# A change to a kernel

A Trainium2 kernel in Tile. Each change is traced through the code before it is run; then its result is given, and at the end why.

## The inputs

From the reference program:

~~~python
D_MODEL = 4096
BATCH = 1
SEQ = 256
DEPTH = 1
MIX_WIDTH = D_MODEL
NSA_WIDTH = D_MODEL // 2
GM_WIDTH = D_MODEL // 4
MEM_WIDTH = D_MODEL // 4
DH = 128
N_HEADS_NSA = NSA_WIDTH // DH
HEADS_PER_GROUP = 4
N_KV = N_HEADS_NSA // HEADS_PER_GROUP
KV_WIDTH = N_KV * DH
N_BRANCH = 3
CMP_LEN = 32
CMP_STRIDE = 16
SLC_BLOCK = 64
SLC_RATIO = SLC_BLOCK // CMP_STRIDE
TOP_N = 16
WINDOW = 512
Q_BLOCK = 128
CHUNK = 128
GM_GROUPS = 4
GM_DG = GM_WIDTH // GM_GROUPS
MEM_LEN = 256
MEM_HEADS = 4
MEM_DH = MEM_WIDTH // MEM_HEADS
LN_EPS = 1e-5
SPLIT_SIZES = (NSA_WIDTH,
               KV_WIDTH, KV_WIDTH,
               KV_WIDTH, KV_WIDTH,
               KV_WIDTH, KV_WIDTH,
               N_HEADS_NSA * N_BRANCH,
               NSA_WIDTH,
               GM_WIDTH, GM_WIDTH, GM_WIDTH,
               MEM_WIDTH, MEM_WIDTH)
IN_WIDTH = 2 * NSA_WIDTH + 6 * KV_WIDTH + N_HEADS_NSA * N_BRANCH + 3 * GM_WIDTH + 2 * MEM_WIDTH
_first_inputs = setup_inputs
~~~

The reference program's inputs, by name, type and shape:

~~~text
x: float32 [1, 256, 4096]
mem: float32 [1, 256, 4096]
w_in: float32 [4096, 12336]
w_cmp_k1: float32 [4096, 128]
w_cmp_k2: float32 [128, 128]
w_cmp_v1: float32 [4096, 128]
w_cmp_v2: float32 [128, 128]
pe_cmp_k: float32 [32, 128]
pe_cmp_v: float32 [32, 128]
gm_ln_g: float32 [1024]
gm_ln_b: float32 [1024]
w_spatial: float32 [4, 128, 128]
b_spatial: float32 [4, 128]
w_mem_kv: float32 [4096, 2048]
w_out: float32 [4096, 4096]
ln_g: float32 [4096]
ln_b: float32 [4096]
~~~

## The kernel

This version passes the check below. Parts that the changes do not touch are left out, as marked.

~~~python
import heapq
from contextlib import ExitStack
import concourse.bass as bass
import concourse.tile as tile
from concourse import mybir
from concourse.masks import make_identity
from concourse._compat import with_exitstack
F32 = mybir.dt.float32
F32R = mybir.dt.float32r
AF = mybir.ActivationFunctionType
OP = mybir.AluOpType
AX = mybir.AxisListType
P = 128
D_MODEL = 4096
SEQ = 256
NT = SEQ // P
KT = D_MODEL // P
DH = 128
HEADS = 16
HG = 4
KV = 4
N_CMP = 15
CMP_STRIDE = 16
CMP_LEN = 32
GM_GROUPS = 4
LN_EPS = 1e-5
ALPHA = 2.0 ** 0.25
SCALE = DH ** -0.5
MSCALE = 256 ** -0.5
FAR = 1e30
# ... lines 31 to 34 left out
def slope(h):
    return 2.0 ** (-8.0 * (h + 1) / HEADS)
def bcast_rows(ap, n):
    return bass.AP(tensor=ap.tensor, offset=ap.offset, ap=[[0, P], [1, n]])
@with_exitstack
def decoder_layer(ctx: ExitStack, tc: tile.TileContext, x, mem, w_in, w_cmp_k1, w_cmp_k2, w_cmp_v1,
                  w_cmp_v2, pe_cmp_k, pe_cmp_v, gm_ln_g, gm_ln_b, w_spatial, b_spatial, w_mem_kv,
                  w_out, ln_g, ln_b, out):
    nc = tc.nc
    x2, mem2, out2 = x[0], mem[0], out[0]
    const = ctx.enter_context(tc.tile_pool(name="const", bufs=1))
    pages = ctx.enter_context(tc.tile_pool(name="pages", bufs=18))
    wp = ctx.enter_context(tc.tile_pool(name="wp", bufs=3))
    work = ctx.enter_context(tc.tile_pool(name="work", bufs=2))
    psum = ctx.enter_context(tc.tile_pool(name="psum", bufs=4, space=bass.MemoryType.PSUM))
    ctx.enter_context(tc.manual_schedule())
    def page(dtype, name):
        return pages.tile([P, 2048], dtype, name=name, tag="pg")
    def side_bank(name):
        return psum.tile([P, 512], F32, name=name, tag="sd", bufs=4)
    queue, seq, now = [], [0], [0]
# ... lines 56 to 68 stand in the diff
        while queue and queue[0][0] <= now[0]:
            ready, s, cost, fn = heapq.heappop(queue)
            if cost and spent and spent + cost > BUDGET:
                kept.append((ready, s, cost, fn))
                continue
            spent += cost
            fn()
        for k in kept:
            heapq.heappush(queue, k)
    ident = const.tile([P, P], F32, name="ident")
    make_identity(nc, ident)
    eps = const.tile([P, 1], F32, name="eps")
    nc.gpsimd.memset(eps, LN_EPS)
    dist = const.tile([P, SEQ], F32, name="dist")
    nc.gpsimd.iota(dist, pattern=[[-1, SEQ]], base=P, channel_multiplier=1,
                   allow_small_or_imprecise_dtypes=True)
    nc.gpsimd.affine_select(dist, dist, pattern=[[-1, SEQ]], base=P, channel_multiplier=1,
                            compare_op=OP.is_ge, fill=FAR)
    distc = const.tile([P, NT, N_CMP], F32, name="distc")
    nc.gpsimd.iota(distc, pattern=[[P, NT], [-CMP_STRIDE, N_CMP]], base=1 - CMP_LEN,
                   channel_multiplier=1, allow_small_or_imprecise_dtypes=True)
    nc.gpsimd.affine_select(distc, distc, pattern=[[P, NT], [-CMP_STRIDE, N_CMP]], base=1 - CMP_LEN,
                            channel_multiplier=1, compare_op=OP.is_ge, fill=FAR)
    maskc = const.tile([P, NT, N_CMP], F32, name="maskc")
    nc.gpsimd.memset(maskc, 1.0)
    nc.gpsimd.affine_select(maskc, maskc, pattern=[[P, NT], [-CMP_STRIDE, N_CMP]], base=1 - CMP_LEN,
                            channel_multiplier=1, compare_op=OP.is_ge, fill=0.0)
    alibic = const.tile([P, NT, HEADS, N_CMP], F32, name="alibic")
# ... lines 97 to 102 stand in the diff
    wsT = const.tile([P, GM_GROUPS, P], F32, name="wsT")
    bT = const.tile([P, GM_GROUPS], F32, name="bT")
# ... lines 105 to 121 stand in the diff
            nc.tensor.transpose(ps[:, 32:32 + CMP_LEN], pe[:CMP_LEN, 1, :DH], ident[:CMP_LEN, :CMP_LEN])
            nc.tensor.transpose(ps[:, 64:64 + GM_GROUPS], pe[:GM_GROUPS, 0, DH:2 * DH],
                                ident[:GM_GROUPS, :GM_GROUPS])
            later(lambda: (nc.vector.tensor_copy(peT.rearrange("p a l -> p (a l)"), ps[:, 0:64]),
                           nc.vector.tensor_copy(bT, ps[:, 64:64 + GM_GROUPS])))
        def t2():
            ps = side_bank("ps_ws")
# ... lines 129 to 144 stand in the diff
            for b in range(2):
                for t in range(NT):
                    c = (2 * i + b) * P
                    nc.tensor.transpose(ps[:, b * SEQ + t * P:b * SEQ + (t + 1) * P],
                                        nat[:, t, c:c + P], ident)
            pb = ps.rearrange("p (b t) -> p b t", b=2)
            def evac():
                split_from(pb, pv[:, 2 * i:2 * i + 2, 0, :], pv[:, 2 * i:2 * i + 2, 1, :])
            if steps_between:
                later(evac)
            else:
                evac()
# ... lines 157 to 164 stand in the diff
            self.order, self.done, self.name = order, done, name
            self.acc = None
    chunks = []
    memp = [None] * 8
    xp = [None] * 8
    yp = {}
    def x_op(kt, part, t, src):
        return src[kt // 4][:, ((kt % 4) * 2 + part) * SEQ + t * P:((kt % 4) * 2 + part) * SEQ + (t + 1) * P]
    natural = list(range(KT))
    def add(w, col, width, src, done, name, order=natural):
        chunks.append(Chunk(w, col, width, src, order, done, name))
    def to_nat(c, fn=None, name="nat"):
        t = work.tile([P, NT, 512], F32, name=name, tag="nat")
        for i in range(NT):
            if fn:
                fn(t[:, i, :], c.acc[i], i)
# ... lines 181 to 183 left out
    def nat_to_T(nat, evac, name):
        def half(i):
            ps = side_bank(name)
            for b in range(2):
                for t in range(NT):
                    c = (2 * i + b) * P
                    nc.tensor.transpose(ps[:, b * SEQ + t * P:b * SEQ + (t + 1) * P], nat[:, t, c:c + P], ident)
            later(lambda: evac(i, ps))
# ... lines 192 to 194 left out
    def done_km(j):
        def f(c):
            nat = to_nat(c)
            if j == 0:
                kmT[0] = page(F32, "kmT")
            kv = kmT[0].rearrange("p (b t) -> p b t", b=8)
            nat_to_T(nat, lambda i, ps: nc.vector.tensor_copy(
                kv[:, 4 * j + 2 * i:4 * j + 2 * i + 2, :], ps.rearrange("p (b t) -> p b t", b=2)), "ps_km")
        return f
    def done_vm(j):
        def f(c):
            if j == 0:
                vm[0] = page(F32, "vm")
            v = vm[0].rearrange("p (t n) -> p t n", t=NT)
            for i in range(NT):
                nc.scalar.activation(v[:, i, j * 512:(j + 1) * 512], c.acc[i], AF.Copy)
        return f
    def silu_nat(c, name):
        t = work.tile([P, NT, 512], F32, name=name, tag="nat")
# ... lines 214 to 223 left out
        def f(c):
            if j == 0:
                zmT[0] = page(F32, "zmT").rearrange("p (j b t) -> p j b t", j=2, b=4)
            nat_to_T(silu_nat(c, "zm"), half_T(zmT[0][:, j], "zm"), "ps_zm")
        return f
    def y_page(first, name):
        pg = page(F32R, name)
        yp[first // 4] = pg
        return pg.rearrange("p (b s t) -> p b s t", b=4, s=2)
    def gated(ps, z, dst, lo_dst, name):
        y = work.tile([P, 512], F32, name=name, tag="y")
        nc.vector.tensor_tensor(y.rearrange("p (b t) -> p b t", b=z.shape[1]), ps, z, op=OP.mult)
        yv = y.rearrange("p (b t) -> p b t", b=z.shape[1])
        later(lambda: split_from(yv, dst, lo_dst))
    def done_qm(j):
        def f(c):
            if j == 0:
                qmT[0] = page(F32, "qmT").rearrange("p (j b t) -> p j b t", j=2, b=4)
            def scaled(o, a, i):
                nc.scalar.activation(o, a, AF.Copy, scale=MSCALE)
            nat_to_T(to_nat(c, scaled, "qm"), half_T(qmT[0][:, j], "qm"), "ps_qm")
            later(lambda: mem_attention(j), 4, 0.0)
        return f
    def mem_attention(j):
        kv = kmT[0].rearrange("p (b t) -> p b t", b=8)
        vv = vm[0].rearrange("p (t n) -> p t n", t=NT)
        yv = y_page(24 + 4 * j, f"y_mem{j}")
        prob, pT, ops = {}, {}, []
        def scores(t):
            ps = side_bank("ps_ms")
            for hh in range(2):
                for b in range(2):
                    blk = 2 * hh + b
                    nc.tensor.matmul(ps[:, hh * SEQ:(hh + 1) * SEQ], qmT[0][:, j, blk, t * P:(t + 1) * P],
                                     kv[:, 4 * j + blk, :], start=(b == 0), stop=(b == 1))
            def soft():
# ... lines 260 to 276 stand in the diff
            for m in range(2):
                for t in range(NT):
                    nc.tensor.transpose(ps[:, m * SEQ + t * P:m * SEQ + (t + 1) * P],
                                        prob[t][:, hh * SEQ + m * P:hh * SEQ + (m + 1) * P], ident)
            pt = work.tile([P, 512], F32, name="pTm", tag="pT", bufs=3)
            pT[hh] = pt
            later(lambda: nc.scalar.activation(pt, ps, AF.Copy))
        def pv(hh):
            ps = side_bank("ps_mo")
            for b in range(2):
                for m in range(2):
                    n = ((2 * j + hh) * 2 + b) * P
                    nc.tensor.matmul(ps[:, b * SEQ:(b + 1) * SEQ], vv[:, m, n:n + P],
                                     pT[hh][:, m * SEQ:(m + 1) * SEQ], start=(m == 0), stop=(m == 1))
# ... lines 291 to 296 stand in the diff
            nat = to_nat(c)
            pg = page(F32, f"blk{which}").rearrange("p (a g t) -> p a g t", a=2, g=KV)
            def evac(i, ps):
                for a in range(2):
                    pe = peT[:, which, a * CMP_STRIDE:(a + 1) * CMP_STRIDE]
                    nc.vector.tensor_tensor(
                        pg[:, a, 2 * i:2 * i + 2, :].rearrange("p g (j l) -> p (g j) l", l=CMP_STRIDE),
                        ps.rearrange("p (j l) -> p j l", l=CMP_STRIDE),
                        pe[:, None, :].to_broadcast([P, 32, CMP_STRIDE]), op=OP.add)
            nat_to_T(nat, evac, "ps_c")
            later(lambda: compress(which, pg), 4)
        return f
    def compress(which, pg):
        w1d = (w_cmp_k1, w_cmp_v1)[which]
# ... lines 311 to 328 stand in the diff
            nc.scalar.activation(t[:, 0, :], acc[0][:, :n], AF.Copy)
            nc.vector.tensor_tensor(t[:, 1, :], t[:, 0, :], t[:, 0, :], op=OP.mult)
            nc.vector.tensor_tensor(t[:, 2, :], t[:, 1, :], t[:, 0, :], op=OP.mult)
            nc.vector.scalar_tensor_tensor(t[:, 3, :], t[:, 2, :], GELU_A, t[:, 0, :], op0=OP.mult, op1=OP.add)
            nc.scalar.activation(t[:, 4, :], t[:, 3, :], AF.Tanh, scale=GELU_C)
        def gelu2():
            nc.vector.tensor_scalar(t[:, 1, :], t[:, 4, :], 1.0, 0.5, op0=OP.add, op1=OP.mult)
            nc.vector.tensor_tensor(t[:, 5, :], t[:, 1, :], t[:, 0, :], op=OP.mult)
        def second():
            ps = side_bank("ps_c2")
            if which == 0:
                nc.tensor.matmul(ps[:, :n], w2[:, 0, :], t[:, 5, :], start=True, stop=True)
                later(lambda: nc.vector.tensor_copy(kcT.rearrange("p g j -> p (g j)"), ps[:, :n]))
            else:
                for g in range(KV):
                    nc.tensor.matmul(ps[:N_CMP, g * DH:(g + 1) * DH], t[:, 5, g * N_CMP:(g + 1) * N_CMP],
# ... lines 345 to 350 left out
    kswT, vsw = [None], [None]
    def done_k(br):
        def f(c):
            if br == 0:
                kswT[0] = page(F32, "kswT").rearrange("p (g r t) -> p g r t", g=KV, r=2)
            nat = to_nat(c)
            def evac(i, ps):
                nc.scalar.activation(kswT[0][:, 2 * i:2 * i + 2, br, :], ps.rearrange("p (g t) -> p g t", g=2),
                                     AF.Copy)
            nat_to_T(nat, evac, "ps_k")
        return f
    def done_v(br, lo, hi, src=0):
        def f(c):
            if vsw[0] is None:
                vsw[0] = page(F32, "vsw").rearrange("p (r t n) -> p r t n", r=2, t=NT)
            for i in range(NT):
                nc.scalar.activation(vsw[0][:, br, i, lo:hi], c.acc[i][:, src:src + hi - lo], AF.Copy)
        return f
    def done_vg(c):
        done_v(1, 280, 512)(c)
        for i in range(NT):
            nc.scalar.activation(gates[:, i, :], c.acc[i][:, 232:280], AF.Sigmoid)
    zq = {}
    def done_zn(g):
        def f(c):
            zq[g] = page(F32, f"zq{g}").rearrange("p (a h t) -> p a h t", a=2, h=HG)
            nat_to_T(silu_nat(c, "zn"), half_T(zq[g][:, 0], "zn"), "ps_zn")
        return f
    def done_q(g):
        def f(c):
            def scaled(o, a, i):
                nc.scalar.activation(o, a, AF.Copy, scale=SCALE)
            nat_to_T(to_nat(c, scaled, "q"), half_T(zq[g][:, 1], "q"), "ps_q")
            later(lambda: nsa(g), 4)
        return f
# ... lines 386 to 484 stand in the diff
            if j == 0:
                vraw[0] = page(F32, "vraw").rearrange("p (t n) -> p t n", t=NT)
                gmst[0] = const.tile([P, NT, 2, 6], F32, name="gmst")
            for i in range(NT):
                nc.scalar.activation(vraw[0][:, i, j * 512:(j + 1) * 512], c.acc[i], AF.Copy)
                nc.vector.bn_stats(gmst[0][:, i, j, :], c.acc[i])
            if j == 1:
                gm_norm()
        return f
    def gm_norm():
        gb = [work.tile([P, 2, 512], F32, name=n, tag="nat") for n in ("gmg", "gmb")]
        gv = [t.rearrange("p a n -> p (a n)") for t in gb]
        nc.sync.dma_start(gv[0], bcast_rows(gm_ln_g, 1024))
        nc.sync.dma_start(gv[1], bcast_rows(gm_ln_b, 1024))
        mv = const.tile([P, NT, 4], F32, name="gmmv")
# ... lines 500 to 506 left out
        def norm(i):
# ... lines 508 to 526 left out
        items = [(0, stats), (0, lambda: None), (0, stats2), (0, lambda: norm(0)), (0, lambda: norm(1))]
# ... lines 528 to 531 left out
    def done_zg(j):
        def f(c):
            z = silu_nat(c, "zg")
            for i in range(NT):
                s = svb[0][:, i, j * 512:(j + 1) * 512]
                nc.vector.tensor_tensor(s, s, z[:, i, :], op=OP.mult)
        return f
    def done_u(j):
        def f(c):
            nat = work.tile([P, NT, 512], F32, name="yg", tag="nat")
            for i in range(NT):
                nc.vector.tensor_tensor(nat[:, i, :], c.acc[i], svb[0][:, i, j * 512:(j + 1) * 512], op=OP.mult)
            yv = y_page(16 + 4 * j, f"y_gm{j}")
            def evac(i, ps):
                split_from(ps.rearrange("p (b t) -> p b t", b=2), yv[:, 2 * i:2 * i + 2, 0, :],
# ... lines 547 to 593 stand in the diff
        add(w_mem_kv, 1024 + 512 * j, 512, memp, done_vm(j), f"vm{j}")
    for j in range(2):
        add(w_in, O_ZM + 512 * j, 512, xp, done_zm(j), f"zm{j}")
    for j in range(2):
        add(w_in, O_QM + 512 * j, 512, xp, done_qm(j), f"qm{j}")
    add(w_in, O_KC, 512, xp, done_cmp(0), "kc")
    add(w_in, O_VC, 512, xp, done_cmp(1), "vc")
    add(w_in, O_KS, 512, xp, done_k(0), "ks")
    add(w_in, O_VS, 512, xp, done_v(0, 0, 512), "vs")
    add(w_in, O_KW, 512, xp, done_k(1), "kw")
    add(w_in, O_VW, 280, xp, done_v(1, 0, 280), "vw")
    add(w_in, O_VW + 280, 280, xp, done_vg, "vg")
    for g in range(KV):
        add(w_in, O_ZN + 512 * g, 512, xp, done_zn(g), f"zn{g}")
        add(w_in, O_Q + 512 * g, 512, xp, done_q(g), f"q{g}")
    for j in range(2):
        add(w_in, O_V + 512 * j, 512, xp, done_gv(j), f"gv{j}")
    for j in range(2):
        add(w_in, O_ZG + 512 * j, 512, xp, done_zg(j), f"zg{j}")
    for j in range(2):
        add(w_in, O_U + 512 * j, 512, xp, done_u(j), f"u{j}")
    y_order = list(range(24, 32)) + list(range(0, 16)) + list(range(16, 24))
# ... lines 616 to 674 stand in the diff
        products(i, 1)
        if i < 16 and i % 2 == 0 and i // 2 + 1 < 8:
            g = i // 2 + 1
            memp[g] = page(F32R, f"mem{g}")
            transposed_group(mnat[g], memp[g], "ps_m", False)
        if i == 17:
            build_alibic()
            load_small()
        if c.name == "vm1" and k % 4 == 0:
            g = k // 4
            xp[g] = page(F32R, f"x{g}")
# ... lines 686 to 697 stand in the diff
def kernel(**inputs):
    import numpy as _np
    import concourse.bacc as _bacc
    import concourse.tile as _tile
    from concourse import mybir as _mybir
    from concourse.bass_utils import run_bass_kernel_spmd as _run
    nc = _bacc.Bacc("TRN2", target_bir_lowering=False, num_devices=1, dynamic_dma_scratch_size=1024)
    arrays, args = {}, []
    for name in _INS:
        a = _np.ascontiguousarray(inputs[name])
        arrays[f"in_{name}_dram"] = a
        args.append(nc.dram_tensor(f"in_{name}_dram", a.shape, _mybir.dt.from_np(a.dtype), kind="ExternalInput").ap())
    for i, (shape, dtype) in enumerate(_OUTS):
        dt = _mybir.dt.from_np(_np.dtype(dtype))
        args.append(nc.dram_tensor(f"out_{i}_dram", shape, dt, kind="ExternalOutput").ap())
# ... lines 713 to 716 left out
~~~

## The check

Each version is built for the chip and then run in the instruction-level simulator with its race detector on. The run must end, and the outputs must be finite and agree with the reference within bounds. A version can fail by a data race, a semaphore race, a deadlock, NaN or inf, wrong values, a read of memory that it has not written, or a refusal by the build. The simulator fills memory that was never written with NaN and refuses most reads of bytes that still belong to an earlier tile. Tile gives a tile its slot at its first write; tiles of one tag take their slots in the order in which the code first writes them, while other ready work may be reordered; a deadlock over slots is found when the kernel is built. The race detector takes semaphore waits and drains, with what follows from them, as order. Queue order serves between TensorE's matmuls and transposes, except in the row-tile case below; on another engine it does not order a compute instruction's write after an earlier compute instruction's read, whatever the distance. It also counts as data races, when nothing orders them, two engines on one PSUM bank and 32-partition quadrant, reads included; two matmuls from different row tiles of one tiling mode into one bank and quadrant; and two Pool instructions in which different Q7 cores both read or both write the same 16 partitions, the cores being counted from each operand's start partition. A wait on an engine's compute instruction covers its earlier compute instructions. Most reads of SBUF or PSUM bytes last written under another tensor's name are refused, padding included.

## Change 1, to the kernel above

~~~diff
--- before.py
+++ after.py
@@ -56,13 +56,13 @@
     def later(fn, delay=1, cost=0.0):
         seq[0] += 1
         heapq.heappush(queue, (now[0] + delay, seq[0], cost, fn))
-    def chain(items, delay=1):
-        items = list(items)
+    def chain(items):
+        items = [it if len(it) == 3 else (1,) + it for it in items]
         def go(i):
-            items[i][1]()
+            items[i][2]()
             if i + 1 < len(items):
-                later(lambda: go(i + 1), delay, items[i + 1][0])
-        later(lambda: go(0), delay, items[0][0])
+                later(lambda: go(i + 1), *items[i + 1][:2])
+        later(lambda: go(0), *items[0][:2])
     BUDGET = 1.1
     def run_side():
         spent, kept = 0.0, []
@@ -97,6 +97,10 @@
     def build_alibic():
         for h in range(HEADS):
             nc.vector.tensor_scalar_mul(alibic[:, :, h, :], distc, -slope(h))
+    fst = const.tile([P, NT, 8, 6], F32, name="fst")
+    lnc = const.tile([P, NT, 35], F32R, name="lnc")
+    mv = const.tile([P, NT, 5], F32, name="mv")
+    nc.gpsimd.memset(lnc.bitcast(F32), 1.0)
     gates = const.tile([P, NT, HEADS * 3], F32, name="gates")
     kcT = const.tile([P, KV, N_CMP], F32, name="kcT")
     vcn = const.tile([N_CMP, KV, DH], F32, name="vcn")
@@ -105,17 +109,16 @@
     peT = const.tile([P, 2, CMP_LEN], F32, name="peT")
     w2 = const.tile([P, 2, DH], F32, name="w2")
     def load_small():
-        nc.sync.dma_start(w2[:, 0, :], w_cmp_k2)
-        nc.sync.dma_start(w2[:, 1, :], w_cmp_v2)
         pe = work.tile([P, 2, 512], F32, name="pe", tag="nat")
-        nc.sync.dma_start(pe[:CMP_LEN, 0, :DH], pe_cmp_k)
-        nc.sync.dma_start(pe[:CMP_LEN, 1, :DH], pe_cmp_v)
-        nc.sync.dma_start(pe[:GM_GROUPS, 0, DH:2 * DH], b_spatial)
         ws = work.tile([P, 2, 512], F32, name="ws", tag="nat")
         wsv = ws[:, 0, :].rearrange("p (g s) -> p g s", g=GM_GROUPS)
-        nc.sync.dma_start(wsv, w_spatial.rearrange("g t s -> t g s"))
-        nc.gpsimd.affine_select(wsv, wsv, pattern=[[0, GM_GROUPS], [-1, P]], base=0,
-                                channel_multiplier=1, compare_op=OP.is_ge, fill=0.0)
+        for k, (dst, src) in enumerate((
+                (w2[:, 0, :], w_cmp_k2), (w2[:, 1, :], w_cmp_v2), (pe[:CMP_LEN, 0, :DH], pe_cmp_k),
+                (pe[:CMP_LEN, 1, :DH], pe_cmp_v), (pe[:GM_GROUPS, 0, DH:2 * DH], b_spatial),
+                (wsv, w_spatial.rearrange("g t s -> t g s")))):
+            later(lambda dst=dst, src=src: nc.sync.dma_start(dst, src), k + 1)
+        later(lambda: nc.gpsimd.affine_select(wsv, wsv, pattern=[[0, GM_GROUPS], [-1, P]], base=0,
+                                              channel_multiplier=1, compare_op=OP.is_ge, fill=0.0), 8)
         def t1():
             ps = side_bank("ps_small")
             nc.tensor.transpose(ps[:, 0:CMP_LEN], pe[:CMP_LEN, 0, :DH], ident[:CMP_LEN, :CMP_LEN])
@@ -129,16 +132,19 @@
             for g in range(GM_GROUPS):
                 nc.tensor.transpose(ps[:, g * P:(g + 1) * P], wsv[:, g, :], ident)
             later(lambda: nc.scalar.activation(wsT.rearrange("p g t -> p (g t)"), ps, AF.Copy))
-        later(t1, 6, 0.3)
-        later(t2, 8, 0.5)
+        later(t1, 9, 0.3)
+        later(t2, 11, 0.5)
     def split_from(src, hi, lo):
         nc.scalar.activation(hi, src, AF.Copy)
         nc.vector.tensor_tensor(lo, src, hi.bitcast(F32), op=OP.subtract)
-    def load_rows(src, kg, name):
+    def load_rows(src, kg, name, pieces=1):
         t = work.tile([P, NT, 512], F32, name=name, tag="nat")
-        nc.sync.dma_start(t, src[:, kg * 512:(kg + 1) * 512].rearrange("(t p) d -> p t d", p=P))
+        v = src[:, kg * 512:(kg + 1) * 512].rearrange("(t p) d -> p t d", p=P)
+        for q in range(pieces):
+            c = slice(q * 512 // pieces, (q + 1) * 512 // pieces)
+            nc.sync.dma_start(t[:, :, c], v[:, :, c])
         return t
-    def transposed_group(nat, pg, name, steps_between):
+    def transposed_group(nat, pg, name, steps_between, after=lambda i: None):
         pv = pg.rearrange("p (b s t) -> p b s t", b=4, s=2)
         def half(i):
             ps = side_bank(name)
@@ -157,8 +163,9 @@
         if steps_between:
             chain([(0.45, lambda: half(0)), (0.45, lambda: half(1))])
         else:
-            half(0)
-            half(1)
+            for i in range(2):
+                half(i)
+                after(i)
     class Chunk:
         def __init__(self, w, col, width, ops, order, done, name):
             self.w, self.col, self.width, self.ops = w, col, width, ops
@@ -260,17 +267,19 @@
                 nm = work.tile([P, 8], F32, name="nm", tag="st", bufs=6)
                 nc.vector.tensor_reduce(nm[:, 0:2], ps.rearrange("p (h m) -> p h m", h=2), axis=AX.X,
                                         op=OP.max, negate=True)
-                pr = work.tile([P, 512], F32, name="pm", tag="sm", bufs=5)
-                for hh in range(2):
-                    nc.scalar.activation(pr[:, hh * SEQ:(hh + 1) * SEQ], ps[:, hh * SEQ:(hh + 1) * SEQ], AF.Exp,
-                                         bias=nm[:, hh:hh + 1], accum_out=nm[:, 2 + hh:3 + hh])
+                pr = work.tile([P, 512], F32, name="pm", tag="sm", bufs=6)
                 prob[t] = pr
+                def exps():
+                    for hh in range(2):
+                        nc.scalar.activation(pr[:, hh * SEQ:(hh + 1) * SEQ], ps[:, hh * SEQ:(hh + 1) * SEQ], AF.Exp,
+                                             bias=nm[:, hh:hh + 1], accum_out=nm[:, 2 + hh:3 + hh])
                 def norm():
                     nc.vector.reciprocal(nm[:, 4:6], nm[:, 2:4])
                     for hh in range(2):
                         nc.vector.tensor_scalar_mul(pr[:, hh * SEQ:(hh + 1) * SEQ],
                                                     pr[:, hh * SEQ:(hh + 1) * SEQ], nm[:, 4 + hh:5 + hh])
-                later(norm)
+                later(exps)
+                later(norm, 2)
             later(soft)
         def trans(hh):
             ps = side_bank("ps_mt")
@@ -291,6 +300,7 @@
             later(lambda: gated(ps.rearrange("p (b t) -> p b t", b=2), zmT[0][:, j, 2 * hh:2 * hh + 2, :],
                                 yv[:, 2 * hh:2 * hh + 2, 0, :], yv[:, 2 * hh:2 * hh + 2, 1, :], "ym"))
         chain([(1.7, lambda: scores(0)), (1.7, lambda: scores(1)), (0, lambda: None), (0, lambda: None),
+               (0, lambda: None),
                (0.45, lambda: trans(0)), (0.45, lambda: trans(1)), (1.7, lambda: pv(0)), (1.7, lambda: pv(1))])
     def done_cmp(which):
         def f(c):
@@ -311,18 +321,16 @@
         acc = [None]
         w1 = {}
         def load(i):
-            w1[i] = work.tile([P, 8, P], F32, name="w1", tag="w1", bufs=2)
-            nc.sync.dma_start(w1[i], w1d[i * 1024:(i + 1) * 1024, :].rearrange("(l p) h -> p l h", p=P))
+            w1[i] = page(F32, "w1").rearrange("p (l h) -> p l h", h=P)
+            nc.sync.dma_start(w1[i], w1d[i * 2048:(i + 1) * 2048, :].rearrange("(l p) h -> p l h", p=P))
         def mm(i):
             if i == 0:
                 acc[0] = side_bank("ps_h")
             for l in range(8 * i, 8 * i + 8):
                 a, r = divmod(l, CMP_STRIDE)
                 blk = pg[:, a].rearrange("p g (j l) -> p g j l", l=CMP_STRIDE)[:, :, a:a + N_CMP, r]
-                nc.tensor.matmul(acc[0][:, :KV * N_CMP].rearrange("p (g j) -> p g j", g=KV), w1[i][:, l % 8, :],
+                nc.tensor.matmul(acc[0][:, :KV * N_CMP].rearrange("p (g j) -> p g j", g=KV), w1[i // 2][:, l % 16, :],
                                  blk, start=(l == 0), stop=(l == CMP_LEN - 1))
-            if i + 2 < 4:
-                load(i + 2)
         n = KV * N_CMP
         t = work.tile([P, 6, n], F32, name="gelu", tag="gelu", bufs=1)
         def gelu():
@@ -386,99 +394,94 @@
     def nsa(g):
         yv = y_page(4 * g, f"y_nsa{g}")
         zT, qT = zq[g][:, 0], zq[g][:, 1]
-        items = []
-        for t in range(NT):
-            items += nsa_block(g, t, yv, zT, qT)
+        a, b = (nsa_block(g, t, yv, zT, qT) for t in range(NT))
+        items = [a["cmp"], b["cmp"]] + a["scores"] + b["scores"][:2] + a["norm"] + b["scores"][2:]
+        items += a["out"] + b["norm"] + b["out"]
         chain(items)
     def nsa_block(g, t, yv, zT, qT):
         nk = (t + 1) * P
         d = dist[:, SEQ - nk:]
-        st = {}
-        def begin():
-            st["s"] = work.tile([P, 64], F32, name="coef", tag="coef", bufs=2)
+        hu = 2 - t
+        s = work.tile([P, 64], F32, name="coef", tag="coef", bufs=4)
+        pc = work.tile([P, HG, 16], F32, name="pc", tag="pc", bufs=4)
+        pcv = pc[:, :, :N_CMP]
+        probs, pT, o = {}, {}, [None]
         def cmp_scores():
-            begin()
             ps = side_bank("ps_sc")
             for h in range(HG):
                 nc.tensor.matmul(ps[:, h * N_CMP:(h + 1) * N_CMP], qT[:, h, t * P:(t + 1) * P], kcT[:, g, :],
                                  start=True, stop=True)
-            later(lambda: cmp_soft(ps))
-        def cmp_soft(ps):
-            pc = work.tile([P, HG, 16], F32, name="pc", tag="pc", bufs=2)
-            s, p = st["s"], pc[:, :, :N_CMP]
-            st["pc"] = pc
-            nc.vector.tensor_tensor(p, ps[:, :HG * N_CMP].rearrange("p (h j) -> p h j", h=HG),
-                                    alibic[:, t, 4 * g:4 * g + 4, :], op=OP.add)
-            nc.vector.tensor_reduce(s[:, 48:52], p, axis=AX.X, op=OP.max, negate=True)
-            nc.vector.tensor_tensor(p, p, s[:, 48:52, None].to_broadcast([P, HG, N_CMP]), op=OP.add)
-            nc.scalar.activation(p, p, AF.Exp)
+            def soft():
+                nc.vector.tensor_tensor(pcv, ps[:, :HG * N_CMP].rearrange("p (h j) -> p h j", h=HG),
+                                        alibic[:, t, 4 * g:4 * g + 4, :], op=OP.add)
+                nc.vector.tensor_reduce(s[:, 48:52], pcv, axis=AX.X, op=OP.max, negate=True)
+                nc.vector.tensor_tensor(pcv, pcv, s[:, 48:52, None].to_broadcast([P, HG, N_CMP]), op=OP.add)
             def fin():
-                nc.vector.tensor_tensor(p, p, maskc[:, t, None, :].to_broadcast([P, HG, N_CMP]), op=OP.mult)
-                nc.vector.tensor_reduce(s[:, 0:12:3], p, axis=AX.X, op=OP.add)
-            later(fin)
-        def scores(h):
+                nc.vector.tensor_tensor(pcv, pcv, maskc[:, t, None, :].to_broadcast([P, HG, N_CMP]), op=OP.mult)
+                nc.vector.tensor_reduce(s[:, 0:12:3], pcv, axis=AX.X, op=OP.add)
+            later(soft, 1)
+            later(lambda: nc.scalar.activation(pcv, pcv, AF.Exp), 2)
+            later(fin, 3)
+        def scores(u):
             ps = side_bank("ps_s")
-            nc.tensor.matmul(ps[:, :2 * nk].rearrange("p (r k) -> p r k", r=2), qT[:, h, t * P:(t + 1) * P],
-                             kswT[0][:, g, :, :nk], start=True, stop=True)
-            later(lambda: soft(h, ps))
-        def soft(h, ps):
-            s = st["s"]
-            p = work.tile([P, 2, SEQ], F32, name="p", tag="sm", bufs=5)
-            st["p", h] = p
-            nc.vector.scalar_tensor_tensor(p[:, :, :nk], d[:, None, :].to_broadcast([P, 2, nk]),
-                                           -slope(4 * g + h),
-                                           ps[:, :2 * nk].rearrange("p (r k) -> p r k", r=2),
-                                           op0=OP.mult, op1=OP.add)
-            nc.vector.tensor_reduce(s[:, 24 + 2 * h:26 + 2 * h], p[:, :, :nk], axis=AX.X, op=OP.max, negate=True)
-            for r in range(2):
-                nc.scalar.activation(p[:, r, :nk], p[:, r, :nk], AF.Exp,
-                                     bias=s[:, 24 + 2 * h + r:25 + 2 * h + r],
-                                     accum_out=s[:, 3 * h + 1 + r:3 * h + 2 + r])
+            p = work.tile([P, hu, 2, nk], F32, name="p", tag="sm", bufs=6)
+            psv = ps.rearrange("p (h r k) -> p h r k", h=hu, r=2)
+            for i in range(hu):
+                h = hu * u + i
+                probs[h] = p[:, i]
+                nc.tensor.matmul(psv[:, i], qT[:, h, t * P:(t + 1) * P], kswT[0][:, g, :, :nk], start=True, stop=True)
+            def soft():
+                for i in range(hu):
+                    nc.vector.scalar_tensor_tensor(p[:, i], d[:, None, :].to_broadcast([P, 2, nk]),
+                                                   -slope(4 * g + hu * u + i), psv[:, i], op0=OP.mult, op1=OP.add)
+                nc.vector.tensor_reduce(s[:, 24 + 2 * hu * u:24 + 2 * hu * (u + 1)],
+                                        p.rearrange("p h r k -> p (h r) k"), axis=AX.X, op=OP.max, negate=True)
+            def exps():
+                for i in range(hu):
+                    h = hu * u + i
+                    for r in range(2):
+                        nc.scalar.activation(p[:, i, r], p[:, i, r], AF.Exp,
+                                             bias=s[:, 24 + 2 * h + r:25 + 2 * h + r],
+                                             accum_out=s[:, 3 * h + 1 + r:3 * h + 2 + r])
+            later(soft, 1)
+            later(exps, 2)
         def coefs():
-            s = st["s"]
             nc.vector.tensor_scalar_max(s[:, 0:12], s[:, 0:12], 1e-30)
             nc.vector.reciprocal(s[:, 12:24], s[:, 0:12])
             nc.vector.tensor_tensor(s[:, 12:24], s[:, 12:24], gates[:, t, 12 * g:12 * g + 12], op=OP.mult)
-            p = st["pc"][:, :, :N_CMP]
-            nc.vector.tensor_tensor(p, p, s[:, 12:24:3, None].to_broadcast([P, HG, N_CMP]), op=OP.mult)
+            nc.vector.tensor_tensor(pcv, pcv, s[:, 12:24:3, None].to_broadcast([P, HG, N_CMP]), op=OP.mult)
         def weigh(h):
-            s = st["s"]
             for r in range(2):
-                nc.vector.tensor_scalar_mul(st["p", h][:, r, :nk], st["p", h][:, r, :nk],
-                                            s[:, 13 + 3 * h + r:14 + 3 * h + r])
+                nc.vector.tensor_scalar_mul(probs[h][:, r], probs[h][:, r], s[:, 13 + 3 * h + r:14 + 3 * h + r])
         def trans(r, kb):
             ps = side_bank("ps_pt")
             n = P if r < 2 else N_CMP
             for h in range(HG):
-                src = st["p", h][:, r, kb * P:(kb + 1) * P] if r < 2 else st["pc"][:, h, :N_CMP]
+                src = probs[h][:, r, kb * P:(kb + 1) * P] if r < 2 else pcv[:, h]
                 nc.tensor.transpose(ps[:n, h * P:(h + 1) * P], src, ident)
             pt = work.tile([P, 512], F32, name="pT", tag="pT", bufs=3)
-            st["pT", r, kb] = pt
+            pT[r, kb] = pt
             later(lambda: nc.scalar.activation(pt[:n], ps[:n], AF.Copy))
-        terms = [(r, kb) for kb in range(t + 1) for r in range(2)]
-        terms = [(2, 0)] + terms
+        terms = [(2, 0)] + [(r, kb) for kb in range(t + 1) for r in range(2)]
         def pv(i):
             r, kb = terms[i]
             if i == 0:
-                st["o"] = side_bank("ps_o")
+                o[0] = side_bank("ps_o")
             w = vcn[:, g, :] if r == 2 else vsw[0][:, r, kb, g * DH:(g + 1) * DH]
             n = P if r < 2 else N_CMP
-            nc.tensor.matmul(st["o"], w, st["pT", r, kb][:n], start=(i == 0), stop=(i == len(terms) - 1))
+            nc.tensor.matmul(o[0], w, pT[r, kb][:n], start=(i == 0), stop=(i == len(terms) - 1))
             if i == len(terms) - 1:
-                later(lambda: gated(st["o"].rearrange("p (b t) -> p b t", b=HG), zT[:, :, t * P:(t + 1) * P],
+                later(lambda: gated(o[0].rearrange("p (b t) -> p b t", b=HG), zT[:, :, t * P:(t + 1) * P],
                                     yv[:, :, 0, t * P:(t + 1) * P], yv[:, :, 1, t * P:(t + 1) * P], "yn"))
-        items = [(0.2, cmp_scores)]
-        items += [(0.43 * (t + 1), lambda h=h: scores(h)) for h in range(HG)]
-        items += [(0, lambda: None), (0, lambda: None), (0, coefs)]
-        items += [(0, lambda h=h: (weigh(h), weigh(h + 1))) for h in (0, 2)]
-        tr = [(0.45, lambda a=a: trans(*a)) for a in terms]
-        pvs = [(0.86, lambda i=i: pv(i)) for i in range(len(terms))]
-        both = [tr[0], tr[1]]
+        out = [(1, 0.45, lambda: trans(*terms[0])), (0, 0.45, lambda: trans(*terms[1]))]
         for i in range(len(terms)):
-            both.append(pvs[i])
+            out.append((1, 0.86, lambda i=i: pv(i)))
             if i + 2 < len(terms):
-                both.append(tr[i + 2])
-        return items + both
+                out.append((0, 0.2, lambda i=i: trans(*terms[i + 2])))
+        return {"cmp": (0, 0.2, cmp_scores),
+                "scores": [(1, 0.86, lambda u=u: scores(u)) for u in range(HG // hu)],
+                "norm": [(2, 0, coefs), (1, 0, lambda: (weigh(0), weigh(1))), (1, 0, lambda: (weigh(2), weigh(3)))],
+                "out": out}
     vraw, svb, gmst = [None], [None], [None]
     def done_gv(j):
         def f(c):
@@ -547,47 +550,69 @@
                            yv[:, 2 * i:2 * i + 2, 1, :])
             nat_to_T(nat, evac, "ps_yg")
         return f
-    res, fst, gbp = [None] * 4, [None], [None] * 4
+    res, gb = [None] * 4, [None] * 2
+    xr, gr = {}, {}
     def res_of(i, n):
         return res[2 * i + n // 4][:, (n % 4) * 512:(n % 4 + 1) * 512]
     def before_out(n):
-        return load_rows(x2, n, "xr")
-    xr = {}
+        xr[n] = load_rows(x2, n, "xr")
+        gr[n] = work.tile([P, NT, 512], F32, name="gr", tag="nat")[:, 0, :]
+        nc.sync.dma_start(gr[n], bcast_rows(ln_g[n * 512:(n + 1) * 512], 512))
+    def load_gb(s):
+        t = page(F32, "gbraw")
+        gb[s] = page(F32R, "gb")
+        for p0 in (0, 32):
+            for r, n, v in ((0, 2, ln_g), (2, 1, ln_b)):
+                v = v[s * 2048:(s + 1) * 2048]
+                nc.sync.dma_start(t[p0 + r:p0 + r + n], bass.AP(tensor=v.tensor, offset=v.offset,
+                                                                ap=[[0, n], [1, 2048]]))
+        def parts(q):
+            c = slice(q * 512, (q + 1) * 512)
+            nc.scalar.activation(gb[s][0:3, c], t[0:3, c], AF.Copy)
+            nc.scalar.activation(gb[s][32:35, c], t[32:35, c], AF.Copy)
+            nc.vector.tensor_tensor(gb[s][32:35, c], t[32:35, c], gb[s][32:35, c].bitcast(F32), op=OP.subtract)
+        for q in range(4):
+            later(lambda q=q: parts(q), 4 + 2 * q)
+    def residual(n, i, acc):
+        if n % 4 == 0:
+            res[2 * i + n // 4] = page(F32, f"res{i}_{n}")
+        r = res_of(i, n)
+        nc.vector.scalar_tensor_tensor(r, xr[n][:, i, :], ALPHA, acc, op0=OP.mult, op1=OP.add)
+        nc.vector.bn_stats(fst[:, i, n, :], r)
+    def times_g(n, i):
+        r = res_of(i, n)
+        nc.vector.tensor_tensor(r, r, gr[n], op=OP.mult)
     def done_out(n):
         def f(c):
-            if n == 0:
-                fst[0] = const.tile([P, NT, 8, 6], F32, name="fst")
-            for i in range(NT):
-                if n % 4 == 0:
-                    res[2 * i + n // 4] = page(F32, f"res{i}_{n}")
-                r = res_of(i, n)
-                nc.vector.scalar_tensor_tensor(r, xr[n][:, i, :], ALPHA, c.acc[i], op0=OP.mult, op1=OP.add)
-                nc.vector.bn_stats(fst[0][:, i, n, :], r)
-            if n == 7:
-                last_norm()
-        return f
-    def load_gb():
-        for k, src in enumerate((ln_g, ln_b)):
-            for s in range(2):
-                gbp[2 * k + s] = page(F32, f"gb{k}{s}")
-                nc.sync.dma_start(gbp[2 * k + s], bcast_rows(src[s * 2048:(s + 1) * 2048], 2048))
-    def last_norm():
-        mv = const.tile([P, NT, 5], F32, name="mv")
-        for i in range(NT):
-            nc.vector.bn_aggr(mv[:, i, 0:2], fst[0][:, i].rearrange("p a s -> p (a s)"))
-            nc.scalar.activation(mv[:, i, 2:3], mv[:, i, 1:2], AF.Sqrt, bias=eps)
-        for i in range(NT):
-            nc.vector.reciprocal(mv[:, i, 3:4], mv[:, i, 2:3])
-            nc.vector.scalar_tensor_tensor(mv[:, i, 4:5], mv[:, i, 0:1], -1.0, mv[:, i, 3:4], op0=OP.mult, op1=OP.mult)
-        for i in range(NT):
-            for n in range(4):
-                r = res[2 * i + n // 2][:, (n % 2) * 1024:(n % 2 + 1) * 1024]
-                g = gbp[n // 2][:, (n % 2) * 1024:(n % 2 + 1) * 1024]
-                b = gbp[2 + n // 2][:, (n % 2) * 1024:(n % 2 + 1) * 1024]
-                nc.scalar.activation(r, r, AF.Identity, bias=mv[:, i, 4:5], scale=mv[:, i, 3:4])
-                nc.vector.tensor_tensor(r, r, g, op=OP.mult)
-                nc.vector.tensor_tensor(r, r, b, op=OP.add)
-                nc.sync.dma_start(out2[i * P:(i + 1) * P, n * 1024:(n + 1) * 1024], r)
+            for i in range(NT):
+                residual(n, i, c.acc[i])
+            for i in range(NT):
+                times_g(n, i)
+        return f
+    lnr = [None] * NT
+    def ln_coefs(i):
+        nc.vector.bn_aggr(mv[:, i, 0:2], fst[:, i].rearrange("p a s -> p (a s)"))
+        nc.scalar.activation(mv[:, i, 2:3], mv[:, i, 1:2], AF.Sqrt, bias=eps)
+        nc.vector.reciprocal(mv[:, i, 3:4], mv[:, i, 2:3])
+        nc.vector.scalar_tensor_tensor(mv[:, i, 4:5], mv[:, i, 0:1], -1.0, mv[:, i, 3:4], op0=OP.mult, op1=OP.mult)
+        nmr = mv[:, i, 4:5].to_broadcast([P, 2])
+        nc.vector.tensor_copy(lnc[:, i, 0:33:32], nmr)
+        nc.vector.tensor_tensor(lnc[:, i, 1:34:32], nmr, lnc[:, i, 0:33:32].bitcast(F32), op=OP.subtract)
+    def ln_rows(i):
+        ps = side_bank("ps_lnc")
+        nc.tensor.transpose(ps[:35, :P], lnc[:, i, :].bitcast(F32), ident)
+        lnr[i] = work.tile([35, P], F32R, name="lnr", tag="lnr", bufs=2)
+        nc.vector.tensor_copy(lnr[i], ps[:35, :P])
+    def ln_piece(i, n):
+        ps = side_bank("ps_ln")
+        c = slice((n % 4) * 512, (n % 4 + 1) * 512)
+        nc.tensor.matmul(ps, lnr[i][0:3], gb[n // 4][0:3, c], start=True, stop=False)
+        nc.tensor.matmul(ps, lnr[i][32:35], gb[n // 4][32:35, c], start=False, stop=True)
+        def out():
+            r = res_of(i, n)
+            nc.vector.scalar_tensor_tensor(r, r, mv[:, i, 3:4], ps, op0=OP.mult, op1=OP.add)
+            nc.sync.dma_start(out2[i * P:(i + 1) * P, n * 512:(n + 1) * 512], r)
+        return out
     for j in range(2):
         add(w_mem_kv, 512 * j, 512, memp, done_km(j), f"km{j}")
     for j in range(2):
@@ -616,59 +641,67 @@
     for n in range(8):
         add(w_out, 512 * n, 512, yp, done_out(n), f"out{n}", y_order)
     KG = 2
+    LEAD = 5
+    NS = KT // KG
     steps = [(c, k) for c in chunks for k in range(0, KT, KG)]
     nsteps = len(steps)
+    tail = nsteps - NS
     raw, parts = {}, {}
-    def load(i):
+    def load(i, pieces=1):
         if i >= nsteps:
             return
         c, k = steps[i]
-        t = wp.tile([P, KG, 512], F32, name="w", tag="w", bufs=3)
+        t = wp.tile([P, KG, 512], F32, name="w", tag="w", bufs=4)
         r0 = c.order[k] * P
-        nc.sync.dma_start(t[:, :, :c.width],
-                          c.w[r0:r0 + KG * P, c.col:c.col + c.width].rearrange("(k p) n -> p k n", p=P))
+        src = c.w[r0:r0 + KG * P, c.col:c.col + c.width].rearrange("(k p) n -> p k n", p=P)
+        for q in range(pieces):
+            ks = slice(q * KG // pieces, (q + 1) * KG // pieces)
+            nc.sync.dma_start(t[:, ks, :c.width], src[:, ks])
         raw[i] = t
     def split(i, j):
         if i >= nsteps:
             return
         c = steps[i][0]
-        hi = wp.tile([P, 512], F32R, name="wh", tag="wh", bufs=4)
-        lo = wp.tile([P, 512], F32R, name="wl", tag="wl", bufs=4)
+        if i >= tail and i % 3:
+            if j == 0:
+                parts[i] = page(F32R, "wt").rearrange("p (j s n) -> p j s n", j=KG, s=2)
+            hi, lo = parts[i][:, j, 0], parts[i][:, j, 1]
+        else:
+            hi = wp.tile([P, 512], F32R, name="wh", tag="wh", bufs=4)
+            lo = wp.tile([P, 512], F32R, name="wl", tag="wl", bufs=4)
         split_from(raw[i][:, j, :c.width], hi[:, :c.width], lo[:, :c.width])
         parts[i, j] = hi, lo
-    def products(i, j):
+    def products(i, j, tiles=range(NT)):
         c, k = steps[i]
-        hi, lo = parts.pop((i, j))
+        hi, lo = parts[i, j]
         kt = c.order[k + j]
         first, last = k + j == 0, k + j == KT - 1
-        for t in range(NT):
+        for t in tiles:
             a = c.acc[t][:, :c.width]
             xh, xl = x_op(kt, 0, t, c.ops), x_op(kt, 1, t, c.ops)
             nc.tensor.matmul(a, xh, lo[:, :c.width], start=first, stop=False)
             nc.tensor.matmul(a, xl, hi[:, :c.width], start=False, stop=False)
             nc.tensor.matmul(a, xh, hi[:, :c.width], start=False, stop=last)
     mnat = {}
-    mnat[0] = load_rows(mem2, 0, "mn")
-    load(0)
+    mnat[0] = load_rows(mem2, 0, "mn", 2)
+    load(0, 2)
     mnat[1] = load_rows(mem2, 1, "mn")
     load(1)
+    load(2)
     memp[0] = page(F32R, "mem0")
-    transposed_group(mnat[0], memp[0], "ps_m", False)
-    split(0, 0)
-    split(0, 1)
-    for i in range(nsteps):
+    transposed_group(mnat[0], memp[0], "ps_m", False, lambda i: split(0, i))
+    for i in range(tail):
         now[0] = i
         c, k = steps[i]
         if k == 0:
             c.acc = [psum.tile([P, 512], F32, name=f"acc{t}", tag="acc", bufs=4) for t in range(NT)]
-        load(i + 2)
+        load(i + 3)
         if i < 16 and i % 2 == 0 and i // 2 + 2 < 8:
             mnat[i // 2 + 2] = load_rows(mem2, i // 2 + 2, "mn")
         if c.name.startswith("out") and k == 4:
-            n = int(c.name[3:])
-            xr[n] = before_out(n)
-            if n == 1:
-                load_gb()
+            before_out(int(c.name[3:]))
+        if c.name in ("out2", "out3") and k == 8:
+            load_gb(int(c.name[3:]) - 2)
         split(i + 1, 0)
         products(i, 0)
         split(i + 1, 1)
@@ -686,12 +719,47 @@
             nat = load_rows(x2, g, "xn")
             later(lambda nat=nat, g=g: transposed_group(nat, xp[g], "ps_x", True), 1)
         if k == KT - KG:
-            if c.name == "out7":
-                c.done(c)
-            else:
-                later(lambda c=c: c.done(c), 1)
+            later(lambda c=c: c.done(c), 1)
+        run_side()
+    c = chunks[-1]
+    c.acc = [psum.tile([P, 512], F32, name=f"acc{t}", tag="acc", bufs=4) for t in range(NT)]
+    side = []
+    for k in range(NS + LEAD):
+        i = tail + k
+        now[0] = i
+        load(i + 3)
+        if k == 2:
+            before_out(7)
+            nc.scalar.activation(mv[:, 0, 2:3], eps, AF.Sqrt)
+        split(i + 1, 0)
+        if k < NS:
+            products(i, 0, (0,))
+        if k >= LEAD:
+            products(i - LEAD, 0, (1,))
+        split(i + 1, 1)
+        if k < NS:
+            products(i, 1, (0,))
+        if k >= LEAD:
+            products(i - LEAD, 1, (1,))
+        if k == NS - 1:
+            residual(7, 0, c.acc[0])
+            ln_coefs(0)
+        if k == NS:
+            times_g(7, 0)
+            ln_rows(0)
+        if k > NS:
+            side += [ln_piece(0, n) for n in range(2 * (k - NS - 1), min(8, 2 * (k - NS)))]
+            for f in side:
+                f()
+            side = []
         run_side()
     assert not queue, len(queue)
+    residual(7, 1, c.acc[1])
+    ln_coefs(1)
+    times_g(7, 1)
+    ln_rows(1)
+    for n in range(8):
+        ln_piece(1, n)()
 _INS = ["x", "mem", "w_in", "w_cmp_k1", "w_cmp_k2", "w_cmp_v1", "w_cmp_v2", "pe_cmp_k", "pe_cmp_v",
         "gm_ln_g", "gm_ln_b", "w_spatial", "b_spatial", "w_mem_kv", "w_out", "ln_g", "ln_b"]
 _OUTS = [((1, SEQ, D_MODEL), "float32")]
~~~

### Trace

1. Hunks in order.
- `chain`: items may carry their own delay.
- New const tile `lnc` (F32R, [P,2,35], memset 1.0 through a bitcast); the const tiles `fst` and `mv` are now allocated here.
- `load_small`: DMAs deferred to delays 1..6, `affine_select` 8, `t1` 9, `t2` 11.
- `load_rows` takes `pieces`; `transposed_group` takes `after`.
- `mem_attention`: "sm" bufs 5 to 6, `exps` deferred, one more idle item.
- `compress`: `w1` becomes a "pg" page of 2048 rows, indexed `w1[i // 2][:, l % 16, :]`.
- `nsa`: both query blocks interleaved; "coef", "pc" bufs 4; `p` is [P,hu,2,nk]; banks under "sd".
- Final norm: `gr` ("nat"), `load_gb` (pages, partitions 0..2 and 32..34), `ln_coefs`, `ln_rows`, `ln_piece` with two matmuls into "ps_ln".
- Main loop: "w" bufs 3 to 4, prefetch `i + 3`, "wt" pages in the tail, token tile 1 lagging by `LEAD`.

2. `load_small`, called at step 17. The `pe` loads fall at steps 20..22, `wsv` at 23, the select at 25, `t1` at 26, `t2` at 28. Every write is traced before its reader. Do `pe` and `ws` block the two "nat" slots? km0 finishes at step 16, km1 at 32, so no other "nat" tile is first written between 20 and 28. Closed.

3. `compress`. Each weight has 32·128 = 4096 rows, so `load(0)` and `load(1)` cover them. For `mm(3)`, l = 24..31 reads `w1[1][:, 8..15]`, rows 2048+8·128 onward, which is block l. The calls to `load` are in left-out lines 345 to 350; their count is not guessed.

4. `nsa` indices. t=0: nk=128, hu=2, two `scores` items; t=1: nk=256, hu=1, four items. `psv` spans 2·2·128 = 512 and 1·2·256 = 512 columns, one bank. The max for head h = hu·u+i lands at column 24+2h+r, the column `exps` reads. "sm" tiles: 2+4 = 6, equal to `bufs=6`.

5. `nsa` timing, with T the start. Both `cmp` at T (`fin` at T+3). a scores at T+1, T+2 (exps T+3, T+4); b scores 0, 1 at T+3, T+4; a `coefs` at T+6, after all twelve sums; weighs T+7, T+8; b scores 2, 3 at T+9, T+10 (exps up to T+12); a out T+11..T+14; b `coefs` T+16. Budget deferral postpones a chain item and everything after it, while zero-cost closures run on time. `weigh` precedes `trans` in both blocks.

6. "pT" with 3 slots. Block b has five terms: trans0, trans1, pv0, trans2, pv1, trans3, pv2, trans4, pv3, pv4. The copy for trans(i+2) comes one step later, and pv(i+2) two steps later; pT3 reuses the slot of pT0, already read by pv0. "sd": `ps_o` plus at most three `ps_pt` banks, each evacuated a step later. No cycle appears.

7. "nat" in the out chunks. At k=4 of out n, `xr[n]` and `gr[n]` take both slots; they are released by `residual` and `times_g`, traced one step after the chunk ends, before k=4 of chunk n+1. In the tail `before_out(7)` is at k=2, after `done_out(6)` at k=0. Consistent.

8. Pages in the tail. Live: 8 `yp`, 4 `res`, 2 `gb` = 14 of 18, leaving 4 for "wt". There are 35 chunks, nsteps = 560, tail = 544, 544 % 3 = 1. Steps tail+0, +1, +3, +4, +6 use pages; +2, +5, +8 use "wh"/"wl". A page for step m is written at k=m−1 and last read at k=m+5. At k=5, `split` writes the fifth page (step +6) while +0, +1, +3, +4 are held; +0 is freed by `products(i - LEAD, 1, (1,))` of the same k. Is that a cycle? That matmul is queued on TensorE after `split(i + 1, 0)` is traced, but it needs only old parts, so TensorE can proceed and release the page. ScalarE and VectorE stall until then, and nothing in step k=5 on TensorE needs them first, since step +5 was split at k=4. For "wh": step +8 is written at k=7 and reuses the slots of +2, freed by tile-1 products at k=7; the same argument holds. No deadlock is shown.

9. `load_gb`. `t[0:2]` = g, `t[2]` = b, repeated at partitions 32..34. `parts` writes `gb[0:3]` = high part and `gb[32:35]` = low part; both inputs of the subtract start at partition 32. All rows read by `ln_piece` are written at k = 8+2·(4..10) ≤ 28 of out2 and out3.

10. Values. `lnc` columns 0, 32 hold nmr high, 1, 33 nmr low, 2, 34 stay 1.0. Rows 0..2 give nmr·g_hi + b_hi, rows 32..34 give nmr·g_lo + b_lo. The result is r·g·rstd + nmr·g + b, the layer norm; `bn_stats` runs in `residual` before `times_g` alters r. The warm-up `Sqrt` into `mv[:, 0, 2:3]` is overwritten by `ln_coefs(0)`. Tail pieces for tile 0: k=17..20 give n = 0..7.

11. The two matmuls of `ln_piece`. `nc.tensor.matmul(ps, lnr[i][0:3], gb[n // 4][0:3, c], start=True, stop=False)` has K=3 with operands at partition 0; `nc.tensor.matmul(ps, lnr[i][32:35], gb[n // 4][32:35, c], start=False, stop=True)` has K=3 at partition 32. The Trainium skill, TensorE: Matmul & The Clock Gate, states that the row tile follows the operands' start partition and that slices in distinct row groups run concurrently. These are row tiles 0 and 32 of the same 32-row mode. Both write the whole [128,512] `ps`: one bank, all four quadrants.

12. Is anything between them an order? They are adjacent on TensorE. The second reads `lnr[i]` and `gb`, which were already complete for the first; no wait on the first matmul's completion, no drain and no other engine's instruction stands between them, only queue order. The Trainium skill, PSUM — Partial Sum Buffer, states that different row tiles may not access one bank at the same time, that software must synchronise them, and that the collision was measured as an error. The check names exactly this pair as a data race. It arises at `ln_piece(0, 0)`, tail k=17, and in all 16 pieces.

13. Earlier refusals. SBUF: "w" grows 4 KiB, "sm" 2 KiB, "lnr" 1 KiB, "coef"/"pc" 1 KiB, and "w1" frees 8 KiB, so growth is near zero. `lnc` is F32R but is partly written by an F32-view memset and is read only through `bitcast(F32)`; `lnr` and `gb` are produced by engine writes in F32R. On F32R operands with K=3 at partition 32, the Trainium skill does not say.

14. Weighing. The row-tile pair of steps 11 and 12 is present on every schedule and ranks first. A build refusal over the F32R forms or a slot deadlock in the tight tail would come earlier but is only possible. The forecast is a data race on the "ps_ln" bank.

Verdict before the run: it fails with a data race (chance of passing: 17 in 100).

### Result

The version failed with a data race.

~~~text
PsumBankConflict: PSUM bank conflict (core 0): PE WRITE(ps_ln_14918) and the earlier PE WRITE(ps_ln_14918) both use PSUM bank 2, partitions 0-31, and nothing orders them: the earlier instruction is PE instruction #7732 and engine PE is only synchronized with PE instructions through #7725. PSUM collision: two Tensor Engine matmuls from different row tiles (stationary operands at SBUF partitions 0 and 32, tiling mode 32x128) write the same PSUM bank quadrant (partitions 0-127 and 0-127) without ordering. The PE array runs different row tiles of one tiling mode concurrently; on trn2 this is NRT error 1004 (PSUM_COLLISION) at 4 or more fp32 columns per matmul and silently wrong sums at 1-2 columns.
Prior Instruction I-14919 :  PE Matmult wait:S[DVE_49]>=1599 out=[dt.float32@ps_ln_14918_set:[[512, 128], [1, 512]]] in=[dt.float32r@gb_12847_set:[[2048, 3], [1, 512]], dt.float32r@lnr_14910_set:[[128, 3], [1, 128]]] start_tensor_calc=True stop_tensor_calc=False tile_size=(32, 128) tile_position=(0, 0) 
Current Instruction I-14920 :  PE Matmult out=[dt.float32@ps_ln_14918_set:[[512, 128], [1, 512]]] in=[dt.float32r@gb_12847_set+65536:[[2048, 3], [1, 512]], dt.float32r@lnr_14910_set+4096:[[128, 3], [1, 128]]] start_tensor_calc=False stop_tensor_calc=True tile_size=(32, 128) tile_position=(32, 0)  update:S[PE_49]+=8
~~~

## Trying a fix

Steps 11 and 12 found this fault. PE instruction #7732 (I-14919) is the matmul at partition 0 and I-14920 the one at 32; both write ps_ln_14918, bank 2, in mode 32x128, and PE is synchronized only through #7725.

~~~diff
--- before.py
+++ after.py
@@ -561,4 +561,5 @@
     def load_gb(s):
         t = page(F32, "gbraw")
+        nc.gpsimd.memset(t[0:35], 0.0)
         gb[s] = page(F32R, "gb")
         for p0 in (0, 32):
@@ -569,6 +570,5 @@
         def parts(q):
             c = slice(q * 512, (q + 1) * 512)
-            nc.scalar.activation(gb[s][0:3, c], t[0:3, c], AF.Copy)
-            nc.scalar.activation(gb[s][32:35, c], t[32:35, c], AF.Copy)
+            nc.scalar.activation(gb[s][0:35, c], t[0:35, c], AF.Copy)
             nc.vector.tensor_tensor(gb[s][32:35, c], t[32:35, c], gb[s][32:35, c].bitcast(F32), op=OP.subtract)
         for q in range(4):
@@ -607,6 +607,5 @@
         ps = side_bank("ps_ln")
         c = slice((n % 4) * 512, (n % 4 + 1) * 512)
-        nc.tensor.matmul(ps, lnr[i][0:3], gb[n // 4][0:3, c], start=True, stop=False)
-        nc.tensor.matmul(ps, lnr[i][32:35], gb[n // 4][32:35, c], start=False, stop=True)
+        nc.tensor.matmul(ps, lnr[i][0:35], gb[n // 4][0:35, c], start=True, stop=True)
         def out():
             r = res_of(i, n)
~~~

One matmul over rows 0 to 34 replaces the pair, so no second row tile writes the bank. Rows 3 to 31 add 1.0 times zero: `lnc` is preset to 1.0, and the zeroed `gbraw` rows pass through the copy into `gb`. No page or bank is added. The new Pool memset must precede the DMAs, which Tile orders as overlapping writes. The remaining risk is a fault hidden in the last pieces, or a refusal of the 35-row F32R operands; success is likely. Chance of passing: 88 in 100.

The patched version passed the check.

The run confirms that one 35-row F32R matmul builds, that its outputs agree with the reference within bounds and that the check finds no further fault; the patched version was not run on a chip. The patch cures the fault, since no second row tile writes the bank. It gives up the split into two three-row matmuls, and the `gbraw` DMAs now wait for a Pool memset. The printed code shows no other such pair to mend.

## Why change 1 failed

The deciding rule is in the Trainium skill, PSUM — Partial Sum Buffer: matmuls from different row tiles may not access one bank at once, and software must order them. Queue order on TensorE does not do that. Before the change, the final norm used no matmul: ScalarE applied it and VectorE multiplied and added.

The fault would show on a chip as well: the same page reports error 1004 at 4 or more fp32 columns, and these write 512.

The trace in hindsight. Steps 11 and 12 decided it. Step 8's count is false: the printed `add` calls make 37 chunks, not 35, so nsteps = 592, tail = 576 and 576 % 3 = 0. Steps tail+1, +2, +4, +5 and +7 therefore use pages, and +0, +3 and +6 use "wh"/"wl". The fifth page is that of +7, written at k=6, and it waits for the page of +1, which `products(i - LEAD, 1, (1,))` of the same k frees. The "wh"/"wl" parts of +6, written at k=5, reuse the slots of +0, freed by the tile-1 products of k=5. The argument carries over: at k=6 the TensorE products before that release need only parts already split, those of +6 at k=5 among them, so the conclusion stands.

The first run settles step 14's doubts: the build accepted the F32R forms and found no slot deadlock. Step 3 rested on left-out `load` calls. Step 10's values are borne out by the patched version, which keeps that arithmetic, adds only zero products and agrees with the reference.

To carry over. Where matmuls with small K write one PSUM bank and quadrant, compare the start partitions of their SBUF operands: two from different row tiles of one tiling mode are not ordered by the TensorE queue, whether or not they belong to one accumulation.
